# A change to a kernel

A Trainium2 kernel in Tile. Each change is traced through the code before it is run; then its result is given, and at the end why.

## The inputs

From the reference program:

~~~python
D_MODEL = 2048
BATCH = 1
SEQ = 256
DEPTH = 1
CHUNK = 64
N_HEADS_M = 4
HEAD_DIM_M = 256
D_M = N_HEADS_M * HEAD_DIM_M
N_HEADS_SB = 8
HEAD_DIM_SB = 128
D_SB = N_HEADS_SB * HEAD_DIM_SB
CONV_W = 4
D_FF = 5632
D_PLE = 256
Q_BLOCK = 128
ALPHA = (2.0 * DEPTH) ** 0.25
BETA = (8.0 * DEPTH) ** -0.25
LN_EPS = 1e-5
NEG_BIG = -1e30
F_BIAS_LO = 3.0
F_BIAS_HI = 6.0
IN_COLS = 4 * D_M + 2 * N_HEADS_M + 3 * D_SB + 2 * D_MODEL
kernel_name = "hybrid_mlstm_stickbreaking_macaron_deepnorm"
_drawn_inputs = setup_inputs
def setup_inputs(seed: int = 0) -> dict:
    key = jax.random.key(seed)
    ks = jax.random.split(key, 24)
    f32 = jnp.float32
    def nrm(k, shape, scale):
        return jax.random.normal(k, shape, f32) * scale
    col_scale = jnp.concatenate([
        jnp.ones((2 * D_M,), f32), jnp.full((D_M,), BETA, f32),
        jnp.ones((D_M + 2 * N_HEADS_M + 2 * D_SB,), f32), jnp.full((D_SB,), BETA, f32),
        jnp.ones((2 * D_MODEL,), f32)])
    f_bias = jnp.linspace(F_BIAS_LO, F_BIAS_HI, N_HEADS_M, dtype=f32)
    b_gates_m = jnp.concatenate([nrm(ks[5], (DEPTH, N_HEADS_M), 0.1),
                                 f_bias[None, :] + nrm(ks[6], (DEPTH, N_HEADS_M), 0.1)], axis=-1)
    return {
        "x": nrm(ks[0], (BATCH, SEQ, D_MODEL), 1.0),
        "p": nrm(ks[1], (DEPTH, BATCH, SEQ, D_PLE), 1.0),
        "ffn1_w1": nrm(ks[2], (DEPTH, D_MODEL, D_FF), D_MODEL ** -0.5),
        "ffn1_w3": nrm(ks[3], (DEPTH, D_MODEL, D_FF), D_MODEL ** -0.5),
        "ffn1_w2": nrm(ks[4], (DEPTH, D_FF, D_MODEL), BETA * D_FF ** -0.5),
        "ln1_g": 1.0 + nrm(ks[7], (DEPTH, D_MODEL), 0.02),
        "ln1_b": nrm(ks[8], (DEPTH, D_MODEL), 0.02),
        "w_in": nrm(ks[9], (DEPTH, D_MODEL, IN_COLS), D_MODEL ** -0.5) * col_scale,
        "b_gates_m": b_gates_m,
        "conv_m": nrm(ks[10], (DEPTH, CONV_W, 2 * D_M), CONV_W ** -0.5),
        "norm_m": 1.0 + nrm(ks[11], (DEPTH, D_M), 0.02),
        "w_up_m": nrm(ks[12], (DEPTH, D_M, D_MODEL), BETA * D_M ** -0.5),
        "w_up_sb": nrm(ks[13], (DEPTH, D_SB, D_MODEL), BETA * D_SB ** -0.5),
        "w_out": nrm(ks[14], (DEPTH, D_MODEL, D_MODEL), BETA * D_MODEL ** -0.5),
        "ln2_g": 1.0 + nrm(ks[15], (DEPTH, D_MODEL), 0.02),
        "ln2_b": nrm(ks[16], (DEPTH, D_MODEL), 0.02),
        "ffn2_w1": nrm(ks[17], (DEPTH, D_MODEL, D_FF), D_MODEL ** -0.5),
        "ffn2_w3": nrm(ks[18], (DEPTH, D_MODEL, D_FF), D_MODEL ** -0.5),
        "ffn2_w2": nrm(ks[19], (DEPTH, D_FF, D_MODEL), BETA * D_FF ** -0.5),
        "ln3_g": 1.0 + nrm(ks[20], (DEPTH, D_MODEL), 0.02),
        "ln3_b": nrm(ks[21], (DEPTH, D_MODEL), 0.02),
        "w_ple_gate": nrm(ks[22], (DEPTH, D_MODEL, D_MODEL), D_MODEL ** -0.5),
        "w_ple_proj": nrm(ks[23], (DEPTH, D_PLE, D_MODEL), D_PLE ** -0.5),
    }
def setup_inputs(seed=0):
    import zlib
    import numpy as np
    out = dict(_drawn_inputs(seed))
    spreads = {}
    factors = {'ln1_g': 3.088,
     'ln1_b': 2.885,
     'norm_m': 8.0,
     'ln2_g': 3.022,
     'ln2_b': 3.196,
     'ln3_g': 3.201,
     'ln3_b': 3.073}
    for name, (base, spread) in spreads.items():
        noise = np.random.default_rng([zlib.crc32(name.encode()), seed]).standard_normal(out[name].shape)
        drawn = base * np.exp(spread * noise) if base else spread * noise
        out[name] = jnp.asarray(drawn.astype(out[name].dtype))
    for name, factor in factors.items():
        out[name] = (out[name] * factor).astype(out[name].dtype)
    return out
~~~

## The kernel

This version passes the check below. Parts that the changes do not touch are left out, as marked.

~~~python
import heapq
from contextlib import ExitStack
import concourse.bass as bass
import concourse.tile as tile
from concourse import mybir
from concourse._compat import with_exitstack
F32 = mybir.dt.float32
F32R = mybir.dt.float32r
ACT = mybir.ActivationFunctionType
ALU = mybir.AluOpType
P = 128
S = 256
TT = S // P
D = 2048
FF = 5632
HM, DM = 4, 256
HS, DS = 8, 128
PLE = 256
ALPHA = 2.0 ** 0.25
EPS = 1e-5
COL = 512
PAGES = 44
TEMP_BUFS = 6
RAW_FFN, RAW_MIX, RAW_EDGE = 9, 5, 4
SPLIT_FFN, SPLIT_MIX, SPLIT_EDGE = 7, 6, 11
EDGE = 6
PSUM_BUFS = 8
SKEW = 6
WARM = 5
WARM2 = 2
TURN_GAP = 3.4
DELAY = {
    "after": 14.0, "form": 18.0, "ln_turn": 5.0, "ln_step": 1.7, "h": 8.0, "silu": 6.0, "late": 9.0, "rest": 1.2, "mt": 3.2,
    "sbt": 4.6, "g0": 3.0, "g1": 4.0, "g2": 12.0, "cv0": 1.0, "cv1": 3.5, "cv2": 1.3,
    "m0": 3.0, "m1": 0.6, "m2": 0.6, "m3": 4.6, "m4": 4.6, "s0": 6.6, "s1": 6.7, "s2": 5.0,
}
class Sched:
    def __init__(self):
        self.now = 0.0
        self.heap = []
        self.count = 0
        self.slots = []
    def spawn(self, gen, delay=0.0):
        self.count += 1
        heapq.heappush(self.heap, (self.now + delay, self.count, gen))
    def spaced(self, gen, delay, gap):
        due = self.now + delay
        for t in sorted(self.slots):
            if abs(t - due) < gap - 1e-9:
                due = t + gap
        self.slots = [t for t in self.slots if t > self.now - gap] + [due]
        self.spawn(gen, due - self.now)
    def step(self):
        due, _, gen = heapq.heappop(self.heap)
        try:
            delay = next(gen)
        except StopIteration:
            return
        self.count += 1
        heapq.heappush(self.heap, (max(due, self.now) + delay, self.count, gen))
    def run(self):
        while self.heap and self.heap[0][0] <= self.now + 1e-9:
            self.step()
    def until(self, ready):
        while not ready():
            assert self.heap, "nothing left to run"
            self.step()
class ActT:
    def __init__(self, alloc, forms=None):
        self.alloc = alloc
        self.forms, self.whole = forms, {}
        self.tiles = {}
        self.left = {}
    def get(self, c, tt):
        if (c, tt) not in self.tiles:
            self.tiles[c, tt] = self.alloc()
            self.left[c, tt] = 4
        return self.tiles[c, tt]
    def mark(self, c, tt, n):
        self.left[c, tt] -= n
    def ready(self, c, tt):
        return self.left.get((c, tt)) == 0
class Raw:
    def __init__(self, src, cols, plus=None):
        self.src, self.cols, self.plus, self.tile = src, cols, plus, None
class Weight:
    def __init__(self, raw, loads, frees, make=None, after=None):
        self.raw, self.loads, self.frees, self.make, self.after = raw, loads, frees, make, after
        self.cols, self.uses, self.index, self.made = raw.cols, 0, None, False
class Unit:
    def __init__(self, tile, tt, acc, act, chunk, sub, start, stop, done):
        self.tile, self.cols, self.tt, self.acc = tile, tile.cols, tt, acc
        self.act, self.chunk, self.sub = act, chunk, sub
        self.start, self.stop, self.done = start, stop, done
        tile.uses += 1
class Boundary:
    def __init__(self, mixer):
        self.mixer = mixer
def weave(main, side):
    n = sum(isinstance(u, Unit) for u in main)
    out, at, seen = [], 0, 0
    for u in main:
        out.append(u)
        if isinstance(u, Unit):
            seen += 1
            while at < len(side) and at * n < seen * len(side):
                out.append(side[at])
                at += 1
    return out
def flat(pairs):
    return [u for p in pairs for u in p]
def skewed(pairs):
    return [p[0] for p in pairs] + [p[1] for p in pairs]
@with_exitstack
def kernel_body(
    ctx: ExitStack,
    tc: tile.TileContext,
    x, p, ffn1_w1, ffn1_w3, ffn1_w2, ln1_g, ln1_b, w_in, b_gates_m, conv_m, norm_m,
    w_up_m, w_up_sb, w_out, ln2_g, ln2_b, ffn2_w1, ffn2_w3, ffn2_w2, ln3_g, ln3_b,
    w_ple_gate, w_ple_proj, out,
):
# ... lines 122 to 125 left out
    consts = ctx.enter_context(tc.tile_pool(name="consts", bufs=1))
    res_pool = ctx.enter_context(tc.tile_pool(name="res", bufs=1))
    page_pool = ctx.enter_context(tc.tile_pool(name="page", bufs=PAGES))
    temp_pool = ctx.enter_context(tc.tile_pool(name="temp", bufs=TEMP_BUFS))
    small = ctx.enter_context(tc.tile_pool(name="small", bufs=4))
    ps_pool = ctx.enter_context(tc.tile_pool(name="ps", bufs=PSUM_BUFS, space=bass.MemoryType.PSUM))
    ctx.enter_context(tc.manual_schedule())
    sched = Sched()
    temps = [0]
    def temp():
        sched.until(lambda: temps[0] < TEMP_BUFS)
        temps[0] += 1
        return temp_pool.tile([P, COL], F32, name="temp", tag="temp")
    def drop(n=1):
        temps[0] -= n
    def misc(shape):
        return ps_pool.tile(shape, F32, name="ms", tag="ps")
    def big(shape=(P, 1024)):
        return page_pool.tile(list(shape), F32, name="big", tag="page")
    def act_tile():
        return page_pool.tile([P, 2, 4, P], F32R, name="actT", tag="page")
    tables = {ACT.Silu: "silu_and_others", ACT.Sigmoid: "sigmoid_and_others", ACT.Sqrt: "sqrt_and_others",
              ACT.Exp: "natural_log_exp_and_others", ACT.Ln: "natural_log_exp_and_others"}
    table = [None]
    def use_table(func):
        if func in tables and tables[func] != table[0]:
            table[0] = tables[func]
            nc.scalar.preload_act_table_set(table[0])
    def activate(out, in_, func, **kw):
        use_table(func)
        nc.scalar.activation(out, in_, func, **kw)
    ones = consts.tile([P, P], F32, name="ones")
    nc.vector.memset(ones[:], 1.0)
    ident = consts.tile([P, P], F32, name="ident")
    nc.gpsimd.affine_select(ident[:], ones[:], pattern=[[-1, P]], compare_op=ALU.is_equal,
                            fill=0.0, base=0, channel_multiplier=1)
    eps = consts.tile([P, 1], F32, name="eps")
    nc.vector.memset(eps[:], EPS)
    xres = [res_pool.tile([P, D], F32, name=f"xres{t}") for t in range(TT)]
    def load_x(c, t):
        cs = slice(c * COL, (c + 1) * COL)
        nc.sync.dma_start(out=xres[t][:, cs], in_=x[t * P:(t + 1) * P, cs])
    tri = consts.tile([P, P], F32, name="tri")
    nc.gpsimd.affine_select(tri[:], ones[:], pattern=[[-1, P]], compare_op=ALU.is_ge,
                            fill=0.0, base=0, channel_multiplier=1)
    def split_psum(hi, lo, ps):
        nc.scalar.copy(hi, ps)
        nc.vector.tensor_tensor(out=lo, in0=ps, in1=hi, op=ALU.subtract)
    def transposed(src, act, c, t):
        ps = misc([P, 4, P])
        for k in range(4):
            nc.tensor.transpose(ps[:, k], src[:, k * P:(k + 1) * P], ident[:])
        dst = act.get(c, t)
        nc.scalar.copy(dst[:, 0], ps[:])
        if act.forms:
            if c not in act.whole:
                act.whole[c] = big()
            nc.scalar.copy(act.whole[c][:, t * COL:(t + 1) * COL], ps.rearrange("q k s -> q (k s)"))
        nc.vector.tensor_tensor(out=dst[:, 1], in0=ps[:], in1=dst[:, 0], op=ALU.subtract)
        act.mark(c, t, 4)
        if act.forms and all(act.ready(c, h) for h in range(TT)):
            sched.spawn(form_turn(act, c), DELAY["form"] + 5.0 * c)
    def form_turn(act, c):
        a = [act.whole[c][:, t * COL:(t + 1) * COL] for t in range(TT)]
        s12, s34 = temp(), temp()
        l, r = slice(0, 2 * P), slice(2 * P, 4 * P)
        nc.vector.tensor_tensor(out=s12[:, l], in0=a[1][:, r], in1=a[1][:, l], op=ALU.subtract)
        nc.vector.scalar_tensor_tensor(out=s12[:, r], in0=s12[:, l], scalar=-1.0, in1=a[0][:, l],
                                       op0=ALU.mult, op1=ALU.subtract)
        nc.vector.tensor_tensor(out=s34[:, l], in0=a[0][:, l], in1=a[1][:, l], op=ALU.subtract)
        nc.vector.tensor_tensor(out=s34[:, r], in0=a[0][:, r], in1=s12[:, r], op=ALU.add)
        yield 4.0
        for h, src in enumerate((s12, s34)):
            dst = act.forms.get(c, h)
            split_psum(dst[:, 0], dst[:, 1], src.rearrange("q (k s) -> q k s", s=P))
            drop()
            act.forms.mark(c, h, 4)
    def rows_of(w, r, col0, cols):
        return Raw(w[r:r + 2 * P, col0:col0 + cols].rearrange("(k p) c -> p k c", p=P), cols)
    def plain(raw):
        return Weight(raw, [raw], [raw])
    def group(w, rows, col0, cols, act, done):
        accs = [{} for _ in range(TT)]
        pairs = []
        for i, r in enumerate(rows):
            tile = plain(rows_of(w, r, col0, cols))
            pairs.append([Unit(tile, t, accs[t], act, r // COL, r % COL // P,
                               i == 0, i == len(rows) - 1, done) for t in range(TT)])
        return pairs
    def seven(wa, wb, rows, col0, cols, act, done):
        n = rows // (4 * P)
        accs = {m: {} for m in range(1, 8)}
        def unit(m, i, tile, src, half, sub):
            return Unit(tile, half, accs[m], src, i, sub, i == 0, i == n - 1, lambda ps, t, m=m: done(m, ps))
        def plus(out, a, b):
            def make():
                nc.vector.tensor_tensor(out=out.tile[:, :, :cols], in0=a.tile[:, :, :cols], in1=b.tile[:, :, :cols],
                                        op=ALU.add)
            return make
        units = []
        for m, sub in ((1, 0), (2, 2)):
            for i in range(n):
                units.append(unit(m, i, plain(rows_of(wa, (4 * i + sub) * P, col0, cols)), act, 0, sub))
        for i in range(n):
            b11, b12, b22, b21 = (rows_of(w, (4 * i + sub) * P, col0, cols)
                                  for w, sub in ((wa, 0), (wb, 0), (wb, 2), (wa, 2)))
            t1 = Raw(b12.src, cols, b11.src)
            t3, add = (Raw(b12.src, cols, b22.src), None) if i % 2 else (b12, plus(b12, b12, b22))
            first = Weight(t1, [t1], [])
            units += [
                unit(5, i, first, act.forms, 0, 0),
                unit(7, i, Weight(t3, [t3, b22], [t3], add), act.forms, 1, 0),
                unit(6, i, Weight(t1, [], [], plus(t1, t1, b22), first), act.forms, 0, 2),
                unit(4, i, Weight(b21, [b21], [t1, b21], plus(b21, t1, b21)), act, 1, 2),
                unit(3, i, Weight(b22, [], [b22]), act.forms, 1, 2),
            ]
        return units
    program = []
    def boundary(mixer):
        program.append(Boundary(mixer))
    class Norm:
        def __init__(self, g, b, act, after):
            self.g_in, self.b_in, self.act, self.after = g, b, act, after
            self.stats, self.half = {}, {}
        def load(self):
            use_table(ACT.Sqrt)
            self.g, self.b = [big(), big()], [big(), big()]
            for k in range(2):
                ks = slice(k * 1024, (k + 1) * 1024)
                nc.sync.dma_start(out=self.g[k][:], in_=self.g_in[ks].partition_broadcast(P))
                nc.sync.dma_start(out=self.b[k][:], in_=self.b_in[ks].partition_broadcast(P))
        def chunk(self, t, c):
            if t not in self.stats:
                self.stats[t] = small.tile([P, 4, 6], F32, name="stats", tag="stats")
            nc.vector.bn_stats(out=self.stats[t][:, c], in_=xres[t][:, c * COL:(c + 1) * COL])
            if c == 3:
                sched.spawn(self.finish(t))
        def finish(self, t):
            mv = small.tile([P, 2], F32, name="mv", tag="mv")
            nc.vector.bn_aggr(out=mv[:], in_=self.stats[t][:])
            rstd = small.tile([P, 1], F32, name="rstd", tag="rstd")
            activate(rstd[:], mv[:, 1:2], ACT.Sqrt, bias=eps[:, 0:1])
            nc.vector.reciprocal(out=rstd[:], in_=rstd[:])
            for c in range(4):
# ... lines 270 to 276 left out
                yield DELAY["ln_step"]
        def turn(self, t, c):
            xs = xres[t][:, c * COL:(c + 1) * COL]
            transposed(xs, self.act, c, t)
            if self.after:
                yield DELAY["after"]
                self.after(xs)
            return
            yield
    def scaled(xs):
        nc.gpsimd.tensor_scalar(out=xs, in0=xs, scalar1=ALPHA, scalar2=None, op0=ALU.mult)
    def ffn(w1, w3, w2, act, norm, skew=True, ahead=()):
        n = FF // COL
        hT = ActT(act_tile)
        def turn(src, c, t):
            transposed(src, hT, c, t)
            drop()
            return
            yield
        def up(c):
            s = {}
            def gate(ps, t):
                s[t] = temp()
                activate(s[t][:], ps, ACT.Silu)
            def hidden(ps, t):
                nc.vector.tensor_tensor(out=s[t][:], in0=ps, in1=s[t][:], op=ALU.mult)
                sched.spaced(turn(s[t], c, t), DELAY["h"] + 2.0 * t, TURN_GAP)
            return group(w1, range(0, D, 2 * P), c * COL, COL, act, gate), group(w3, range(0, D, 2 * P), c * COL, COL, act, hidden)
        def up7(c):
            r, held = {}, {}
            def both(out, a, b, op):
                nc.vector.tensor_tensor(out=out, in0=a, in1=b, op=op)
            def done(m, ps):
                held[m] = ps
                if m == 1:
                    r["u"] = temp()
                    nc.scalar.copy(r["u"][:], ps)
                elif m == 2:
                    r["g0"] = temp()
                    both(r["g0"][:], ps, r["u"][:], ALU.add)
                    sched.spawn(silu(r["g0"]), DELAY["silu"])
                elif m == 6:
                    u, v, z = r["u"], temp(), temp()
                    both(u[:], ps, u[:], ALU.add)
                    both(v[:], held[5], u[:], ALU.add)
                    r["v"], r["z"] = v, z
                    sched.spawn(rest(), DELAY["rest"])
                elif m == 4:
                    sched.until(lambda: "rest" in r)
                    both(r["u"][:], ps, r["u"][:], ALU.add)
                    sched.spawn(silu(r["u"]), DELAY["silu"])
                elif m == 3:
                    both(r["v"][:], ps, r["v"][:], ALU.subtract)
                    sched.spawn(late(r["u"], r["v"], r["z"], r["g0"]), DELAY["late"])
            def rest():
                both(r["u"][:], held[7], r["u"][:], ALU.add)
                both(r["z"][:], held[5], r["u"][:], ALU.add)
                r["rest"] = True
                return
                yield
            def silu(x):
                activate(x[:], x[:], ACT.Silu)
                return
                yield
            def late(u, v, z, g0):
                both(v[:], v[:], g0[:], ALU.mult)
                nc.vector.scalar_tensor_tensor(out=z[:], in0=z[:], scalar=-1.0, in1=u[:], op0=ALU.mult, op1=ALU.mult)
                drop(2)
                sched.spaced(turn(v, c, 0), DELAY["h"], TURN_GAP)
                sched.spaced(turn(z, c, 1), DELAY["h"] + 2.0, TURN_GAP)
                return
                yield
            return seven(w1, w3, D, c * COL, COL, act, done)
        def down(*chunks):
            pairs = []
            for g in range(D // COL):
                def add(ps, t, g=g):
                    xs = xres[t][:, g * COL:(g + 1) * COL]
                    nc.vector.scalar_tensor_tensor(out=xs, in0=ps, scalar=0.5, in1=xs,
                                                   op0=ALU.mult, op1=ALU.add)
                    if n - 1 in chunks:
                        norm.chunk(t, g)
                pairs += group(w2, [c * COL + r for c in chunks for r in (0, 2 * P)], g * COL, COL, hT, add)
            return pairs
        gate, hidden = zip(*(up(c) for c in (0, 3, 6, 9)))
        program.extend((skewed(gate[0][:SKEW]) if skew else flat(gate[0][:SKEW])) + flat(gate[0][SKEW:]))
        rest, tail = down(8, 9), down(10)
        main = flat(hidden[0] + gate[1] + down(0) + hidden[1] + down(1) + gate[2] + down(2, 3)
                    + hidden[2] + down(4) + gate[3] + down(5, 6) + hidden[3] + down(7) + rest[:8])
        program.extend(main[:8] + weave(main[8:], [u for c in (1, 2, 4, 5, 7, 8, 10) for u in up7(c)]))
        program.append(norm.load)
        program.extend(ahead)
        program.extend(flat(rest[8:]) + flat(tail[:-SKEW]) + skewed(tail[-SKEW:]))
        boundary(True)
    xT = ActT(act_tile, ActT(act_tile))
    def start(c, t):
        xs = xres[t][:, c * COL:(c + 1) * COL]
        transposed(xs, xT, c, t)
        scaled(xs)
        return
        yield
    x1T = ActT(act_tile)
    norm1 = Norm(ln1_g[0], ln1_b[0], x1T, None)
    ffn(ffn1_w1[0], ffn1_w3[0], ffn1_w2[0], xT, norm1, skew=False, ahead=[lambda: mixer_setup()])
    st = {}
    flags = set()
    def mixer_setup():
        st["sel"] = big()[0:HM, 0:HM * P].rearrange("q (h s) -> q h s", s=P)
        nc.vector.memset(st["sel"], 1.0)
        nc.gpsimd.affine_select(st["sel"], st["sel"], pattern=[[-1, HM], [0, P]], compare_op=ALU.is_equal,
                                fill=0.0, base=0, channel_multiplier=1)
        raw = temp()
        nc.sync.dma_start(out=raw[0:64, 0:P], in_=conv_m[0].rearrange("j (b q) -> (j b) q", q=P))
        st["cw"] = small.tile([P, 64], F32, name="cw", bufs=1)
        st["bi"] = small.tile([HM, 1], F32, name="bi", bufs=1)
        st["bf"] = small.tile([HM, 1], F32, name="bf", bufs=1)
# ... lines 393 to 395 left out
        def later():
            yield 4.0
            ps = misc([P, 64])
            nc.tensor.transpose(ps[:], raw[0:64, 0:P], ident[0:64, 0:64])
            nc.vector.tensor_copy(out=st["cw"][:], in_=ps[:])
            drop()
            flags.add("cw")
        sched.spawn(later())
    def wait(*names):
        while not all(f in flags for f in names):
            yield 0.6
    sq0 = 2 * DM * HM + 2 * DM * HM + 2 * HM
    def sb_columns(ps, t, first, count):
        for which in range(3):
            lo, hi = max(first, 8 * which), min(first + count, 8 * which + 8)
# ... lines 411 to 425 left out
        ps = misc([P, 4, P])
# ... lines 427 to 441 left out
    def gates_done(ps, t):
        stage_g[t] = small.tile([P, 2 * HM], F32, name="gst", tag="gst", bufs=2)
        nc.scalar.copy(stage_g[t][:], ps[:, 0:2 * HM])
        sb_columns(ps[:, 2 * HM:], t, 0, 2)
        if t == TT - 1:
            sched.spawn(gates(), DELAY["g0"])
    def gates():
        ps = misc([HM, 2, S])
# ... lines 450 to 458 left out
        activate(sp, sp, ACT.Exp, scale=-1.0)
        activate(sp, sp, ACT.Ln, bias=ones[0:HM, 0:1])
# ... lines 461 to 470 left out
        ps = misc([P, 2, TT, HM])
        for k, src in enumerate((ig, sp)):
            for t in range(TT):
                nc.tensor.transpose(ps[:, k, t], src[:, t * P:(t + 1) * P], ident[0:HM, 0:HM])
        st["a"] = small.tile([P, TT, HM], F32, name="aT", bufs=1)
        st["em"] = small.tile([P, TT, HM], F32, name="em", bufs=1)
# ... lines 477 to 479 left out
    def qk_done(which, g):
        stage = {}
        def done(ps, t):
            stage[t] = temp()
            nc.scalar.copy(stage[t][:], ps)
            if t == TT - 1:
                sched.spawn(conv(which, g, stage), DELAY["cv0"])
        return done
    def conv(which, g, stage):
        yield from wait("cw")
        for e in range(2):
# ... lines 491 to 496 left out
            if ("qk", h) not in st:
                st["qk", h] = page_pool.tile([P, 2, 2, S], F32, name="qk", tag="page")
# ... lines 499 to 513 left out
    def v_done(g):
        def done(ps, t):
            st["v", t, g] = big()[:, 0:2 * (DM + 1)].rearrange("q (h d) -> q h d", d=DM + 1)
            nc.vector.memset(st["v", t, g][:, :, DM:], 1.0)
            nc.scalar.copy(st["v", t, g][:, :, 0:DM], ps.rearrange("q (h d) -> q h d", d=DM))
            flags.add(("v", t, g))
        return done
    def load_norm_m():
        st["nm"] = big()
        nc.sync.dma_start(out=st["nm"][:], in_=norm_m[0].partition_broadcast(P))
    def mo_done(g):
        def done(ps, t):
            if ("mo", t) not in st:
                st["mo", t] = big()
            cs = slice(g * COL, (g + 1) * COL)
            activate(st["mo", t][:, cs], ps, ACT.Sigmoid)
            nc.gpsimd.tensor_tensor(out=st["mo", t][:, cs], in0=st["mo", t][:, cs],
                                    in1=st["nm"][:, cs], op=ALU.mult)
            flags.add(("mo", t, g))
        return done
    ymT, ysbT = ActT(act_tile), ActT(act_tile)
    def diag(tl):
        return tl[:, 0:512].rearrange("q (a s) -> q a s", s=S)[:, :, 0:P]
    def mlstm(h):
        yield from wait("gates", ("qk", 0, h), ("qk", 1, h), ("v", 0, h // 2), ("v", 1, h // 2))
        d = temp()
        ps = misc([P, S])
# ... lines 541 to 548 left out
        ps = misc([P, 3 * P])
# ... lines 550 to 556 left out
        mv = small.tile([P, TT, 2], F32, name="hmv", tag="hmv")
        r = small.tile([P, TT], F32, name="hr", tag="hr")
# ... lines 559 to 571 left out
        for t in range(TT):
            stats = small.tile([P, 6], F32, name="hst", tag="hst")
            nc.vector.bn_stats(out=stats[:], in_=hs[:, t])
            nc.vector.bn_aggr(out=mv[:, t], in_=stats[:])
        rstd = small.tile([P, TT, 1], F32, name="hrs", tag="hrs")
# ... lines 577 to 597 left out
        ps = misc([P, 3 * P])
# ... lines 599 to 611 left out
        ps = misc([P, 3 * P])
# ... lines 613 to 620 left out
        ps = misc([P, S])
# ... lines 622 to 629 left out
    def in_sequence(gens):
        for g in gens:
            yield from g
# ... lines 633 to 643 left out
    first = 2
# ... lines 645 to 653 left out
    gt = {}
    def gate_done(g, half):
        def done(ps, t):
            if (g, t) not in gt:
                gt[g, t] = big()
            activate(gt[g, t][:, half * COL:(half + 1) * COL], ps, ACT.Sigmoid)
        return done
    def up_done(g, half):
        def done(ps, t):
            a = gt[g, t][:, half * COL:(half + 1) * COL]
            nc.vector.tensor_tensor(out=a, in0=ps, in1=a, op=ALU.mult)
            if half:
                m = gt[g, t][:, 0:COL]
                nc.vector.tensor_tensor(out=m, in0=m, in1=a, op=ALU.add)
                if g == 3:
                    sched.spawn(merge_turn(g, t), DELAY["mt"])
        return done
    def merge_turn(g, t):
        transposed(gt[g, t], mergedT, g, t)
        return
        yield
    def branch(g, half):
        return flat(group(w_in, range(0, D, 2 * P), ga0 + half * D + g * COL, COL, x1T, gate_done(g, half)))
    def ups(g):
        return (flat(group(w_up_m, range(0, HM * DM, 2 * P), g * COL, COL, ymT, up_done(g, 0)))
                + flat(group(w_up_sb, range(0, HS * DS, 2 * P), g * COL, COL, ysbT, up_done(g, 1))))
# ... lines 680 to 687 left out
    def out_done(g):
        def done(ps, t):
            xs = xres[t][:, g * COL:(g + 1) * COL]
            nc.vector.scalar_tensor_tensor(out=xs, in0=xs, scalar=ALPHA, in1=ps, op0=ALU.mult, op1=ALU.add)
            norm2.chunk(t, g)
        return done
# ... lines 694 to 707 left out
    def load_p():
        for t in range(TT):
            raw = temp()
            nc.sync.dma_start(out=raw[:, 0:PLE], in_=p[t * P:(t + 1) * P])
            sched.spawn(turn_p(raw, t), 8.0)
    def turn_p(raw, t):
        ps = misc([P, 2, P])
        for k in range(2):
            nc.tensor.transpose(ps[:, k], raw[:, k * P:(k + 1) * P], ident[:])
        dst = pT.get(0, t)
        split_psum(dst[:, 0, 0:2], dst[:, 1, 0:2], ps[:])
        pT.mark(0, t, 4)
        drop()
        return
        yield
    def proj_done(g):
        def done(ps, t):
            if (g // 2, t) not in proj:
                proj[g // 2, t] = big()
            nc.scalar.copy(proj[g // 2, t][:, (g % 2) * COL:(g % 2 + 1) * COL], ps)
        return done
    def ple_done(c0, n):
        def done(ps, t):
            cs = slice(c0, c0 + n)
            y = temp()[:, :n]
            activate(y, ps, ACT.Sigmoid)
            nc.vector.tensor_tensor(out=y, in0=y, in1=proj[c0 // 1024, t][:, c0 % 1024:c0 % 1024 + n], op=ALU.mult)
            nc.vector.tensor_tensor(out=y, in0=y, in1=xres[t][:, cs], op=ALU.add)
            nc.sync.dma_start(out=out[t * P:(t + 1) * P, cs], in_=y)
            drop()
        return done
    at = len(program) - 24
    program.insert(at, load_p)
    for g in range(4):
        program.extend(flat(group(w_ple_proj[0], range(0, PLE, 2 * P), g * COL, COL, pT, proj_done(g))))
    for c0, n in ((0, COL), (512, COL), (1024, COL), (1536, 256), (1792, 256)):
        program.extend(flat(group(w_ple_gate[0], range(0, D, 2 * P), c0, n, x3T, ple_done(c0, n))))
    def warm(n):
        ps = misc([P, P])
        for _ in range(n):
            nc.tensor.matmul(ps[:], ones[:], ones[:], start=True, stop=True)
    warm(WARM)
    weights, edges = [], []
    for u in program:
        if isinstance(u, Boundary):
            edges.append((len(weights), u.mixer))
        elif isinstance(u, Unit) and u.tile.index is None:
            u.tile.index = len(weights)
            weights.append(u.tile)
    raws = [r for w in weights for r in w.loads]
    splits = {}
    pos = {"load": 0, "split": 0, "at": 0, "raw": 0}
    def limits(j):
        if any(-EDGE <= j - e < EDGE for e, _ in edges):
            return RAW_EDGE, SPLIT_EDGE
        mixer = [m for e, m in edges if e <= j][-1:] == [True]
        return (RAW_MIX, SPLIT_MIX) if mixer else (RAW_FFN, SPLIT_FFN)
    def pieces(j):
        return [slice(0, 1), slice(1, 2)] if j == 0 else [slice(0, 2)]
    def loads(most=len(raws)):
        while pos["load"] < most and pos["raw"] < (4 if pos["at"] < 6 else limits(pos["split"])[0]):
            j = pos["load"]
            r = raws[j]
            r.tile = page_pool.tile([P, 2, COL], F32, name="raw", tag="page")
            for ks in pieces(j):
                nc.sync.dma_start(out=r.tile[:, ks, :r.cols], in_=r.src[:, ks])
                if j == 0 and ks.start == 0:
                    load_x(0, 1)
            if r.plus is not None:
                nc.gpsimd.dma_start(out=r.tile[:, :, :r.cols], in_=r.plus, accum_op=ALU.add)
            pos["load"] += 1
            pos["raw"] += 1
    def make(j):
        if j >= len(weights):
            return
        w = weights[j]
        if w.after is not None and w.after.index >= pos["split"]:
            return
        if w.make and not w.made and all(r.tile is not None for r in w.loads):
            w.make()
            w.made = True
    def split_one():
        j = pos["split"]
        w = weights[j]
        make(j)
        assert w.made or not w.make
        r = w.raw.tile[:, :, :w.cols]
        splits[j] = [page_pool.tile([P, 2, COL], F32R, name="split", tag="page") for _ in range(2)]
        hi, lo = (h[:, :, :w.cols] for h in splits[j])
        for ks in pieces(j):
            nc.scalar.copy(hi[:, ks], r[:, ks])
            make(j + 1)
            if weights[min(j + 1, len(weights) - 1)].made or not weights[min(j + 1, len(weights) - 1)].make:
                make(j + 2)
            nc.vector.tensor_tensor(out=lo[:, ks], in0=r[:, ks], in1=hi[:, ks], op=ALU.subtract)
        pos["split"] += 1
        pos["raw"] -= len(w.frees)
        for r in w.frees:
            r.tile = None
        loads()
    def splits_due():
        most = pos["at"] + 3 if pos["at"] < 8 else len(weights)
        while pos["split"] < most and len(splits) < limits(pos["split"])[1]:
            split_one()
    for c in range(4):
# ... lines 813 to 815 left out
        for t in range(TT):
            if c:
                load_x(c, t)
            sched.spawn(start(c, t), max(0.01 * t, 5.2 * c + 1.3 * t - 2.6))
        loads(2 * c + 2)
    sched.run()
    split_one()
    sched.now = 0.02
# ... lines 824 to 826 left out
    for u in program:
        if isinstance(u, Boundary):
            continue
        if not isinstance(u, Unit):
            u()
            continue
        sched.until(lambda: u.act.ready(u.chunk, u.tt))
        j = u.tile.index
        pos["at"] = max(pos["at"], j)
        while pos["split"] <= j:
            split_one()
        if u.start:
            u.acc["ps"] = ps_pool.tile([P, COL], F32, name="mm", tag="ps")
        ps = u.acc["ps"][:, :u.cols]
        a, w = u.act.tiles[u.chunk, u.tt], splits[j]
        for k in range(2):
            hi, lo = a[:, 0, u.sub + k], a[:, 1, u.sub + k]
            first, last = u.start and k == 0, u.stop and k == 1
            nc.tensor.matmul(ps, hi, w[0][:, k, :u.cols], start=first, stop=False)
            nc.tensor.matmul(ps, hi, w[1][:, k, :u.cols], start=False, stop=False)
            nc.tensor.matmul(ps, lo, w[0][:, k, :u.cols], start=False, stop=last)
        sched.now += 6 * 0.2161 * u.cols / COL
        u.tile.uses -= 1
        if u.tile.uses == 0:
            splits.pop(j)
        if u.stop:
            u.done(ps, u.tt)
        sched.run()
        splits_due()
    assert not sched.heap and not temps[0]
_INS = ["x", "p", "ffn1_w1", "ffn1_w3", "ffn1_w2", "ln1_g", "ln1_b", "w_in", "b_gates_m", "conv_m", "norm_m",
        "w_up_m", "w_up_sb", "w_out", "ln2_g", "ln2_b", "ffn2_w1", "ffn2_w3", "ffn2_w2", "ln3_g", "ln3_b",
        "w_ple_gate", "w_ple_proj"]
_OUTS = [((1, S, D), "float32")]
def kernel(**inputs):
    import numpy as np
    import concourse.bacc as bacc
    from concourse.bass_utils import run_bass_kernel_spmd
    nc = bacc.Bacc("TRN2", target_bir_lowering=False, num_devices=1)
    arrays, args = {}, []
    for name in _INS:
        a = np.ascontiguousarray(inputs[name])
        arrays[f"in_{name}_dram"] = a
        args.append(nc.dram_tensor(f"in_{name}_dram", a.shape, mybir.dt.from_np(a.dtype), kind="ExternalInput").ap())
    for i, (shape, dtype) in enumerate(_OUTS):
        dt = mybir.dt.from_np(np.dtype(dtype))
        args.append(nc.dram_tensor(f"out_{i}_dram", shape, dt, kind="ExternalOutput").ap())
# ... lines 874 to 878 left out
~~~

## The check

Each version is built for the chip and then run in the instruction-level simulator with its race detector on. The run must end, and the outputs must be finite and agree with the reference within bounds. A version can fail by a data race, a semaphore race, a deadlock, NaN or inf, wrong values, a read of memory that it has not written, or a refusal by the build. The simulator fills memory that was never written with NaN and refuses most reads of bytes that still belong to an earlier tile. Tile gives a tile its slot at its first write; tiles of one tag take their slots in the order in which the code first writes them, while other ready work may be reordered; a deadlock over slots is found when the kernel is built.

## Change 1, to the kernel above

~~~diff
--- before.py
+++ after.py
@@ -21,12 +21,11 @@
 COL = 512
 PAGES = 44
 TEMP_BUFS = 6
-RAW_FFN, RAW_MIX, RAW_EDGE = 9, 5, 4
+RAW_FFN, RAW_MIX, RAW_EDGE = 12, 5, 4
 SPLIT_FFN, SPLIT_MIX, SPLIT_EDGE = 7, 6, 11
 EDGE = 6
-PSUM_BUFS = 8
+PSUM_BUFS = 6
 SKEW = 6
-WARM = 5
 WARM2 = 2
 TURN_GAP = 3.4
 DELAY = {
@@ -71,6 +70,7 @@
         self.forms, self.whole = forms, {}
         self.tiles = {}
         self.left = {}
+        self.users = {}
     def get(self, c, tt):
         if (c, tt) not in self.tiles:
             self.tiles[c, tt] = self.alloc()
@@ -78,6 +78,11 @@
         return self.tiles[c, tt]
     def mark(self, c, tt, n):
         self.left[c, tt] -= n
+    def planned(self, c, tt):
+        self.users[c, tt] = self.users.get((c, tt), 0) + 1
+    def used(self, c, tt):
+        self.users[c, tt] -= 1
+        return self.users[c, tt] == 0
     def ready(self, c, tt):
         return self.left.get((c, tt)) == 0
 class Raw:
@@ -87,12 +92,15 @@
     def __init__(self, raw, loads, frees, make=None, after=None):
         self.raw, self.loads, self.frees, self.make, self.after = raw, loads, frees, make, after
         self.cols, self.uses, self.index, self.made = raw.cols, 0, None, False
+        self.then = None
 class Unit:
     def __init__(self, tile, tt, acc, act, chunk, sub, start, stop, done):
         self.tile, self.cols, self.tt, self.acc = tile, tile.cols, tt, acc
         self.act, self.chunk, self.sub = act, chunk, sub
         self.start, self.stop, self.done = start, stop, done
+        self.onto = False
         tile.uses += 1
+        act.planned(chunk, tt)
 class Boundary:
     def __init__(self, mixer):
         self.mixer = mixer
@@ -104,7 +112,8 @@
         if isinstance(u, Unit):
             seen += 1
             while at < len(side) and at * n < seen * len(side):
-                out.append(side[at])
+                if side[at] is not None:
+                    out.append(side[at])
                 at += 1
     return out
 def flat(pairs):
@@ -129,7 +138,9 @@
     temp_pool = ctx.enter_context(tc.tile_pool(name="temp", bufs=TEMP_BUFS))
     small = ctx.enter_context(tc.tile_pool(name="small", bufs=4))
     ps_pool = ctx.enter_context(tc.tile_pool(name="ps", bufs=PSUM_BUFS, space=bass.MemoryType.PSUM))
+    seed_pool = ctx.enter_context(tc.tile_pool(name="seed", bufs=1, space=bass.MemoryType.PSUM))
     ctx.enter_context(tc.manual_schedule())
+    seeded = [seed_pool.tile([P, COL], F32, name=f"seeded{k}") for k in range(2)]
     sched = Sched()
     temps = [0]
     def temp():
@@ -142,7 +153,9 @@
         return ps_pool.tile(shape, F32, name="ms", tag="ps")
     def big(shape=(P, 1024)):
         return page_pool.tile(list(shape), F32, name="big", tag="page")
+    pages = [0]
     def act_tile():
+        pages[0] += 1
         return page_pool.tile([P, 2, 4, P], F32R, name="actT", tag="page")
     tables = {ACT.Silu: "silu_and_others", ACT.Sigmoid: "sigmoid_and_others", ACT.Sqrt: "sqrt_and_others",
               ACT.Exp: "natural_log_exp_and_others", ACT.Ln: "natural_log_exp_and_others"}
@@ -180,6 +193,7 @@
         if act.forms:
             if c not in act.whole:
                 act.whole[c] = big()
+                pages[0] += 1
             nc.scalar.copy(act.whole[c][:, t * COL:(t + 1) * COL], ps.rearrange("q k s -> q (k s)"))
         nc.vector.tensor_tensor(out=dst[:, 1], in0=ps[:], in1=dst[:, 0], op=ALU.subtract)
         act.mark(c, t, 4)
@@ -189,12 +203,13 @@
         a = [act.whole[c][:, t * COL:(t + 1) * COL] for t in range(TT)]
         s12, s34 = temp(), temp()
         l, r = slice(0, 2 * P), slice(2 * P, 4 * P)
-        nc.vector.tensor_tensor(out=s12[:, l], in0=a[1][:, r], in1=a[1][:, l], op=ALU.subtract)
-        nc.vector.scalar_tensor_tensor(out=s12[:, r], in0=s12[:, l], scalar=-1.0, in1=a[0][:, l],
+        nc.vector.tensor_tensor(out=s12[:, l], in0=a[1][:, l], in1=a[1][:, r], op=ALU.subtract)
+        nc.vector.tensor_tensor(out=s12[:, r], in0=s12[:, l], in1=a[0][:, l], op=ALU.subtract)
+        nc.vector.tensor_tensor(out=s34[:, l], in0=a[0][:, l], in1=a[1][:, l], op=ALU.subtract)
+        nc.vector.scalar_tensor_tensor(out=s34[:, r], in0=a[0][:, r], scalar=-1.0, in1=s12[:, r],
                                        op0=ALU.mult, op1=ALU.subtract)
-        nc.vector.tensor_tensor(out=s34[:, l], in0=a[0][:, l], in1=a[1][:, l], op=ALU.subtract)
-        nc.vector.tensor_tensor(out=s34[:, r], in0=a[0][:, r], in1=s12[:, r], op=ALU.add)
         yield 4.0
+        pages[0] -= 1
         for h, src in enumerate((s12, s34)):
             dst = act.forms.get(c, h)
             split_psum(dst[:, 0], dst[:, 1], src.rearrange("q (k s) -> q k s", s=P))
@@ -214,32 +229,40 @@
         return pairs
     def seven(wa, wb, rows, col0, cols, act, done):
         n = rows // (4 * P)
-        accs = {m: {} for m in range(1, 8)}
-        def unit(m, i, tile, src, half, sub):
-            return Unit(tile, half, accs[m], src, i, sub, i == 0, i == n - 1, lambda ps, t, m=m: done(m, ps))
-        def plus(out, a, b):
+        banks = {k: {} for k in "XEBW"}
+        def unit(m, i, tile, src, half, sub, bank, first):
+            u = Unit(tile, half, banks[bank], src, i, sub, first and i == 0, i == n - 1,
+                     lambda ps, t, m=m: done(m, banks))
+            u.onto = not first
+            return u
+        def quarter(w, i, sub):
+            return rows_of(w, (4 * i + sub) * P, col0, cols)
+        def grow(raw, src):
+            def load():
+                nc.gpsimd.dma_start(out=raw.tile[:, :, :cols], in_=src.src, accum_op=ALU.add)
+            return load
+        def plus(a, b):
             def make():
-                nc.vector.tensor_tensor(out=out.tile[:, :, :cols], in0=a.tile[:, :, :cols], in1=b.tile[:, :, :cols],
+                nc.vector.tensor_tensor(out=a.tile[:, :, :cols], in0=a.tile[:, :, :cols], in1=b.tile[:, :, :cols],
                                         op=ALU.add)
             return make
-        units = []
-        for m, sub in ((1, 0), (2, 2)):
-            for i in range(n):
-                units.append(unit(m, i, plain(rows_of(wa, (4 * i + sub) * P, col0, cols)), act, 0, sub))
+        one, five, six, two, four, rest = [], [], [], [], [], []
         for i in range(n):
-            b11, b12, b22, b21 = (rows_of(w, (4 * i + sub) * P, col0, cols)
-                                  for w, sub in ((wa, 0), (wb, 0), (wb, 2), (wa, 2)))
-            t1 = Raw(b12.src, cols, b11.src)
-            t3, add = (Raw(b12.src, cols, b22.src), None) if i % 2 else (b12, plus(b12, b12, b22))
-            first = Weight(t1, [t1], [])
-            units += [
-                unit(5, i, first, act.forms, 0, 0),
-                unit(7, i, Weight(t3, [t3, b22], [t3], add), act.forms, 1, 0),
-                unit(6, i, Weight(t1, [], [], plus(t1, t1, b22), first), act.forms, 0, 2),
-                unit(4, i, Weight(b21, [b21], [t1, b21], plus(b21, t1, b21)), act, 1, 2),
-                unit(3, i, Weight(b22, [], [b22]), act.forms, 1, 2),
-            ]
-        return units
+            t, b21 = quarter(wa, i, 0), quarter(wa, i, 2)
+            w1, w5, w6 = Weight(t, [t], []), Weight(t, [], []), Weight(t, [], [])
+            w1.then, w5.then = grow(t, quarter(wb, i, 0)), grow(t, quarter(wb, i, 2))
+            one.append(unit(1, i, w1, act, 0, 0, "X", True))
+            five.append(unit(5, i, w5, act.forms, 0, 0, "E", True))
+            six.append(unit(6, i, w6, act.forms, 0, 2, "B", False))
+            two.append(unit(2, i, Weight(b21, [b21], []), act, 0, 2, "X", False))
+            four.append(unit(4, i, Weight(t, [], [t, b21], plus(t, b21)), act, 1, 2, "E", False))
+            b12, b22 = quarter(wb, i, 0), quarter(wb, i, 2)
+            rest.append(unit(7, i, Weight(b12, [b12, b22], [b12], plus(b12, b22)), act.forms, 1, 0, "W", False))
+            rest.append(unit(3, i, Weight(b22, [], [b22]), act.forms, 1, 2, "B", False))
+        lead = two[:1]
+        for i in range(n):
+            lead += two[i + 1:i + 2] + four[i:i + 1]
+        return one + five + [None, None] + six + lead + rest
     program = []
     def boundary(mixer):
         program.append(Boundary(mixer))
@@ -303,47 +326,41 @@
                 sched.spaced(turn(s[t], c, t), DELAY["h"] + 2.0 * t, TURN_GAP)
             return group(w1, range(0, D, 2 * P), c * COL, COL, act, gate), group(w3, range(0, D, 2 * P), c * COL, COL, act, hidden)
         def up7(c):
-            r, held = {}, {}
+            s = {}
             def both(out, a, b, op):
                 nc.vector.tensor_tensor(out=out, in0=a, in1=b, op=op)
-            def done(m, ps):
-                held[m] = ps
-                if m == 1:
-                    r["u"] = temp()
-                    nc.scalar.copy(r["u"][:], ps)
+            def done(m, banks):
+                ps = {k: v["ps"][:] for k, v in banks.items() if v}
+                if m == 5:
+                    e = temp()
+                    nc.scalar.copy(e[:], ps["E"])
+                    banks["B"]["ps"], banks["W"]["ps"] = seeded
+                    both(banks["B"]["ps"][:], ps["X"], e[:], ALU.subtract)
+                    drop()
+                elif m == 6:
+                    nc.scalar.copy(banks["W"]["ps"][:], ps["B"])
+                elif m == 4:
+                    s[1] = temp()
+                    nc.scalar.copy(s[1][:], ps["E"])
                 elif m == 2:
-                    r["g0"] = temp()
-                    both(r["g0"][:], ps, r["u"][:], ALU.add)
-                    sched.spawn(silu(r["g0"]), DELAY["silu"])
-                elif m == 6:
-                    u, v, z = r["u"], temp(), temp()
-                    both(u[:], ps, u[:], ALU.add)
-                    both(v[:], held[5], u[:], ALU.add)
-                    r["v"], r["z"] = v, z
-                    sched.spawn(rest(), DELAY["rest"])
-                elif m == 4:
-                    sched.until(lambda: "rest" in r)
-                    both(r["u"][:], ps, r["u"][:], ALU.add)
-                    sched.spawn(silu(r["u"]), DELAY["silu"])
+                    s[0] = temp()
+                    sched.spawn(silu(s[0], ps["X"]), DELAY["silu"])
+                elif m == 7:
+                    both(s[1][:], ps["W"], s[1][:], ALU.add)
+                    sched.spawn(silu(s[1], s[1][:]), DELAY["silu"])
                 elif m == 3:
-                    both(r["v"][:], ps, r["v"][:], ALU.subtract)
-                    sched.spawn(late(r["u"], r["v"], r["z"], r["g0"]), DELAY["late"])
-            def rest():
-                both(r["u"][:], held[7], r["u"][:], ALU.add)
-                both(r["z"][:], held[5], r["u"][:], ALU.add)
-                r["rest"] = True
+                    nc.vector.scalar_tensor_tensor(out=s[0][:], in0=ps["B"], scalar=-1.0, in1=s[0][:],
+                                                   op0=ALU.mult, op1=ALU.mult)
+                    sched.spaced(turn(s[0], c, 0), DELAY["h"], TURN_GAP)
+                    sched.spawn(late(ps["W"]), DELAY["late"])
+            def silu(out, src):
+                activate(out[:], src, ACT.Silu)
                 return
                 yield
-            def silu(x):
-                activate(x[:], x[:], ACT.Silu)
-                return
-                yield
-            def late(u, v, z, g0):
-                both(v[:], v[:], g0[:], ALU.mult)
-                nc.vector.scalar_tensor_tensor(out=z[:], in0=z[:], scalar=-1.0, in1=u[:], op0=ALU.mult, op1=ALU.mult)
-                drop(2)
-                sched.spaced(turn(v, c, 0), DELAY["h"], TURN_GAP)
-                sched.spaced(turn(z, c, 1), DELAY["h"] + 2.0, TURN_GAP)
+            def late(w):
+                nc.vector.scalar_tensor_tensor(out=s[1][:], in0=w, scalar=-1.0, in1=s[1][:],
+                                               op0=ALU.mult, op1=ALU.mult)
+                sched.spaced(turn(s[1], c, 1), DELAY["h"], TURN_GAP)
                 return
                 yield
             return seven(w1, w3, D, c * COL, COL, act, done)
@@ -358,12 +375,11 @@
                         norm.chunk(t, g)
                 pairs += group(w2, [c * COL + r for c in chunks for r in (0, 2 * P)], g * COL, COL, hT, add)
             return pairs
-        gate, hidden = zip(*(up(c) for c in (0, 3, 6, 9)))
+        gate, hidden = zip(*(up(c) for c in (0, 5)))
         program.extend((skewed(gate[0][:SKEW]) if skew else flat(gate[0][:SKEW])) + flat(gate[0][SKEW:]))
         rest, tail = down(8, 9), down(10)
-        main = flat(hidden[0] + gate[1] + down(0) + hidden[1] + down(1) + gate[2] + down(2, 3)
-                    + hidden[2] + down(4) + gate[3] + down(5, 6) + hidden[3] + down(7) + rest[:8])
-        program.extend(main[:8] + weave(main[8:], [u for c in (1, 2, 4, 5, 7, 8, 10) for u in up7(c)]))
+        main = flat(hidden[0] + gate[1] + down(0) + down(1) + down(2) + down(3) + down(4) + hidden[1] + down(6) + down(5, 7))
+        program.extend(main[:8] + weave(main[8:] + flat(rest[:8]), [u for c in (1, 2, 3, 4, 6, 7, 8, 9, 10) for u in up7(c)]))
         program.append(norm.load)
         program.extend(ahead)
         program.extend(flat(rest[8:]) + flat(tail[:-SKEW]) + skewed(tail[-SKEW:]))
@@ -746,7 +762,9 @@
         ps = misc([P, P])
         for _ in range(n):
             nc.tensor.matmul(ps[:], ones[:], ones[:], start=True, stop=True)
-    warm(WARM)
+    for ps in seeded:
+        for k in range(4):
+            nc.tensor.matmul(ps[:, k * P:(k + 1) * P], ones[:], ones[:], start=k == 0, stop=k == 3)
     weights, edges = [], []
     for u in program:
         if isinstance(u, Boundary):
@@ -757,6 +775,9 @@
     raws = [r for w in weights for r in w.loads]
     splits = {}
     pos = {"load": 0, "split": 0, "at": 0, "raw": 0}
+    def mixing():
+        j = pos["split"]
+        return any(-EDGE <= j - e < EDGE for e, _ in edges) or [m for e, m in edges if e <= j][-1:] == [True]
     def limits(j):
         if any(-EDGE <= j - e < EDGE for e, _ in edges):
             return RAW_EDGE, SPLIT_EDGE
@@ -765,7 +786,8 @@
     def pieces(j):
         return [slice(0, 1), slice(1, 2)] if j == 0 else [slice(0, 2)]
     def loads(most=len(raws)):
-        while pos["load"] < most and pos["raw"] < (4 if pos["at"] < 6 else limits(pos["split"])[0]):
+        while (pos["load"] < most and pos["raw"] < (4 if pos["at"] < 6 else limits(pos["split"])[0])
+               and (mixing() or pages[0] + pos["raw"] + 2 * limits(pos["split"])[1] < PAGES)):
             j = pos["load"]
             r = raws[j]
             r.tile = page_pool.tile([P, 2, COL], F32, name="raw", tag="page")
@@ -800,6 +822,8 @@
             if weights[min(j + 1, len(weights) - 1)].made or not weights[min(j + 1, len(weights) - 1)].make:
                 make(j + 2)
             nc.vector.tensor_tensor(out=lo[:, ks], in0=r[:, ks], in1=hi[:, ks], op=ALU.subtract)
+        if w.then:
+            w.then()
         pos["split"] += 1
         pos["raw"] -= len(w.frees)
         for r in w.frees:
@@ -842,13 +866,15 @@
         for k in range(2):
             hi, lo = a[:, 0, u.sub + k], a[:, 1, u.sub + k]
             first, last = u.start and k == 0, u.stop and k == 1
-            nc.tensor.matmul(ps, hi, w[0][:, k, :u.cols], start=first, stop=False)
-            nc.tensor.matmul(ps, hi, w[1][:, k, :u.cols], start=False, stop=False)
-            nc.tensor.matmul(ps, lo, w[0][:, k, :u.cols], start=False, stop=last)
+            nc.tensor.matmul(ps, hi, w[0][:, k, :u.cols], start=first, stop=False, skip_group_check=u.onto)
+            nc.tensor.matmul(ps, hi, w[1][:, k, :u.cols], start=False, stop=False, skip_group_check=u.onto)
+            nc.tensor.matmul(ps, lo, w[0][:, k, :u.cols], start=False, stop=last, skip_group_check=u.onto)
         sched.now += 6 * 0.2161 * u.cols / COL
         u.tile.uses -= 1
         if u.tile.uses == 0:
             splits.pop(j)
+        if u.act.used(u.chunk, u.tt):
+            pages[0] -= 1
         if u.stop:
             u.done(ps, u.tt)
         sched.run()
~~~

### Trace

1. The diff, in order.
- Constants: `RAW_FFN` 9→12, `PSUM_BUFS` 8→6, `WARM` removed.
- `ActT.planned/used`, `Weight.then`, `Unit.onto`, `weave` skipping `None`: Python bookkeeping.
- `seed_pool`: two PSUM tiles `seeded0/1`, [128,512] fp32. `pages[0]` counts actT and `whole` tiles of tag "page".
- `form_turn`: new signs.
- `seven`: four accumulators X, E, B, W; `t` grows by GpSimd accumulate DMA; new unit order.
- `up7`: VectorE seeds B, ScalarE seeds W; new evacuations.
- `ffn`: nine `up7` chunks, two plain.
- `warm(WARM)` replaced by 4 matmuls per seeded tile.
- `loads`: page cap. `split_one`: `w.then()`. Main loop: `skip_group_check`, `used`.

2. PSUM space: tag "ps" has 6 banks, the seeds are 512×4 = 2048 B each, distinct names, one bank each; 6+2 = 8.

3. Algebra. A11, A12 = `a[0]` l, r; A21, A22 = `a[1]` l, r; B11, B21 = `wa` sub 0, 2; B12, B22 = `wb` sub 0, 2. Forms: (0,l) = A21−A22, (0,r) = A21−A22−A11, (1,l) = A11−A21, (1,r) = −A12−A21+A22+A11.
- X = A11B11 + A12B21 = gate, t=0.
- B seed = M1−M5; adding M6 = (A21−A22−A11)(B11+B12+B22) leaves (A21−A22−A11)B22 − A11B12. W copies this.
- B + M3 = −A11B12 − A12B22; `scalar=-1.0` in `m == 3` restores the sign.
- W + M7 = −A21B12 − A22B22; `late` negates it.
- E = M5 + A22(B11+B12+B22+B21) = A21B11 + A21B12 + A22B22 + A22B21; adding W gives A21B11 + A22B21 = gate, t=1.
All four products match.

4. Do matmuls add onto engine-written seeds, or overwrite them? The Trainium skill, "PSUM — Partial Sum Buffer", states that VectorE and ScalarE writes leave the written-bits alone, and warns that a seed survives only where the bit is set. Trip k=0 has `start=True`: it clears the bank's bits on all four quadrants and sets columns 0–127; k=1..3 set 128–511. Every later unit on B or W has `first` False, so `u.start` is False and no bit is cleared again. The seed is added to. X and E are likewise continued without `start` after their stop, bits still set in their own banks.

5. Operands. `both(B, ps["X"], e)` has one PSUM input and an fp32 PSUM output. `scalar.copy(W, ps["B"])` is fp32 PSUM to PSUM, different banks. `m == 7`, `m == 3` and `late` each have one PSUM input. The accumulate DMA is issued from GpSimd into SBUF, as the Trainium skill, "DMA: Bandwidth & Descriptors", requires. All legal.

6. Write before read, per chunk. Order: one0–3, five0–3, six0–3, two0, two1, four0, two2, four1, two3, four2, four3, then (7,3)×4.
- `banks["B"]["ps"]` and `banks["W"]["ps"]` are set at five3's stop, before six0; M1 is complete in X by then.
- W is written at six3's stop, before the first unit 7.
- `s[0]` is written by `silu` 6.0 after two3; ten units at 1.3 each pass before `m == 3` reads it.
- `s[1]`: copied at four3, added at `m == 7`, silu at +6, `late` at +1.3+9.
- Next chunk: B is rewritten 8 side units after `m == 3` read it. W is rewritten 12 side units (at least 15.6) later, after `late` at +9.
Each read is traced after its write, so Tile places the waits.

7. Is `t` changed too early, now that `after` is gone? `w1.then` fires at the end of one_i's split, after `lo` reads `t`; five_i splits later, and the same holds for `w5.then` and six_i. `make` looks two weights ahead. four0 is three or more places after six3 and writes t0. Its `loads=[]` passes trivially, so is `b21.tile` loaded? The earliest make of four3 is inside two3's split, where b21_3 is the tile being split and is only read. `plus(b12, b22)` is guarded by its `loads`. `frees` clear `t` only at four_i. No stale or early access.

8. Weave. `main[8:]` plus `rest[:8]` is 168+16 = 184 units; the side list is 9×30 = 270. Chunks 1, 2, 3, 4, 6, 7, 8, 9, 10 end at main units 21, 41, 62, 82, 103, 123, 144, 164, 184. Their first `down` reads fall at 40, 56, 72, 88, 120, 140, 168, 172, and the tail. hidden[1] ends at 119, chunk 5 is read at 136. Every `sched.until` has its turn spawned.

9. Can `loads` starve a split, leaving `w.raw.tile` None? The cap reads pages + raw < 30. pages = 8 xT + 8 forms + hT. hT peaks at 6 (chunks 5, 6, 7, then 5, 7, 8; chunks 5 and 7 finish at 163 and 167, as chunk 9 arrives near 167 and 170), so raw may reach 8. The most held is t0–3, b21_0, b21_1 = 6, plus one main raw = 7. The limit of 4 applies for `at < 6` and within 6 of an edge; `up7` starts at weight 13 and ends 16 before the boundary. It fits, by one. The boundary ahead of the second `ffn` is left out.

10. Temps: gate[1] holds 2 from main 22 to about 122, `s[0]` and `s[1]` 2, `e` 1: five of 6.

11. Slots of "ps" in the FFN: X, E, two main accumulators and a transpose tile make 5 of 6. The mixer's `misc` lifetimes (conv, gates, mlstm, stick, sb_turn) are left out, so the effect of 6 banks there cannot be traced.

12. Slots of "page". With 18 pages and raw 12 the cap admits 18+12+14 = 44. An hT tile turned afterwards makes the count 45 until a main weight's split frees a raw, since one/five/six free none. Is that a cycle? After a unit that pops its split, the turn runs at 42, giving 43; the next split takes `hi` at 44 and `lo` waits on VectorE. The next single-use unit already has its split and its act tile, and its matmuls release two pages. Its bank is free by step 11. The one VectorE-fed case, six0, has its seed traced in `done`, ahead of `splits_due`. The wait resolves. At the closing edge, 8 raw + 22 split + 6 hT + 5 uncounted `big` = 41.

13. Removed blocks: `warm(WARM)` carried no data; `rest()` and its `until` ordered only tiles that are gone; `warm` itself stays defined.

14. Weighing. No certain fault was found. Possible, in order: a slot deadlock from the page count touching 45 or from 6 banks in the unprinted mixer, then a refusal at build. The riskiest new access is accumulation onto the seeded banks, closed by `start=k == 0` covering all 512 columns and `first and i == 0` never being true for B and W. The version is expected to pass.

Verdict before the run: it passes the check (chance of passing: 60 in 100).

### Result

The version passed the check. It also gave the right result on a Trainium2 chip.

## Why change 1 passed

A near version deadlocked:

~~~text
DeadlockException: Deadlock detected!
Tile split_3451 (needed by I-3453, InstTensorTensor from kernel.py::804) is waiting for a slot of tag 'page' of pool 'page' (bufs=44); all of that tag's slots are held by actT_113, actT_132, actT_171, actT_188, actT_2271, actT_234, actT_2354, actT_257, actT_2833, actT_291, actT_2913, actT_2976, actT_3015, actT_314, actT_3394, actT_424, actT_427, actT_499, actT_502, actT_602, actT_605, actT_636, actT_639, raw_3083, raw_3095, raw_3115, raw_3142, raw_3202, raw_3214, raw_3232, raw_3244, raw_3296, raw_3351, raw_3402, raw_3436, split_3398, split_3399, split_3411, split_3412, split_3422, split_3423,  [cut]
[cut]
~~~

From that version to this one (the hunks that bear on the fault; 5 others are left out):

~~~diff
--- before.py
+++ after.py
@@ -72,4 +71,5 @@
         self.tiles = {}
         self.left = {}
+        self.users = {}
     def get(self, c, tt):
         if (c, tt) not in self.tiles:
@@ -79,4 +79,9 @@
     def mark(self, c, tt, n):
         self.left[c, tt] -= n
+    def planned(self, c, tt):
+        self.users[c, tt] = self.users.get((c, tt), 0) + 1
+    def used(self, c, tt):
+        self.users[c, tt] -= 1
+        return self.users[c, tt] == 0
     def ready(self, c, tt):
         return self.left.get((c, tt)) == 0
@@ -94,5 +99,7 @@
         self.act, self.chunk, self.sub = act, chunk, sub
         self.start, self.stop, self.done = start, stop, done
+        self.onto = False
         tile.uses += 1
+        act.planned(chunk, tt)
 class Boundary:
     def __init__(self, mixer):
@@ -145,5 +154,7 @@
     def big(shape=(P, 1024)):
         return page_pool.tile(list(shape), F32, name="big", tag="page")
+    pages = [0]
     def act_tile():
+        pages[0] += 1
         return page_pool.tile([P, 2, 4, P], F32R, name="actT", tag="page")
     tables = {ACT.Silu: "silu_and_others", ACT.Sigmoid: "sigmoid_and_others", ACT.Sqrt: "sqrt_and_others",
@@ -183,4 +194,5 @@
             if c not in act.whole:
                 act.whole[c] = big()
+                pages[0] += 1
             nc.scalar.copy(act.whole[c][:, t * COL:(t + 1) * COL], ps.rearrange("q k s -> q (k s)"))
         nc.vector.tensor_tensor(out=dst[:, 1], in0=ps[:], in1=dst[:, 0], op=ALU.subtract)
@@ -198,4 +210,5 @@
                                        op0=ALU.mult, op1=ALU.subtract)
         yield 4.0
+        pages[0] -= 1
         for h, src in enumerate((s12, s34)):
             dst = act.forms.get(c, h)
@@ -364,10 +378,10 @@
         gate, hidden = zip(*(up(c) for c in (0, 5)))
         program.extend((skewed(gate[0][:SKEW]) if skew else flat(gate[0][:SKEW])) + flat(gate[0][SKEW:]))
-        rest, tail = down(9), down(10)
-        main = flat(hidden[0] + down(0) + down(1) + gate[1] + down(2) + hidden[1] + down(3, 4) + down(5, 6) + down(7, 8))
-        program.extend(main[:8] + weave(main[8:], [u for c in (1, 2, 3, 4, 6, 7, 8, 9, 10) for u in up7(c)]))
+        rest, tail = down(8, 9), down(10)
+        main = flat(hidden[0] + gate[1] + down(0) + down(1) + down(2) + down(3) + down(4) + hidden[1] + down(6) + down(5, 7))
+        program.extend(main[:8] + weave(main[8:] + flat(rest[:8]), [u for c in (1, 2, 3, 4, 6, 7, 8, 9, 10) for u in up7(c)]))
         program.append(norm.load)
         program.extend(ahead)
-        program.extend(flat(rest) + flat(tail[:-SKEW]) + skewed(tail[-SKEW:]))
+        program.extend(flat(rest[8:]) + flat(tail[:-SKEW]) + skewed(tail[-SKEW:]))
         boundary(True)
     xT = ActT(act_tile, ActT(act_tile))
@@ -760,4 +776,7 @@
     splits = {}
     pos = {"load": 0, "split": 0, "at": 0, "raw": 0}
+    def mixing():
+        j = pos["split"]
+        return any(-EDGE <= j - e < EDGE for e, _ in edges) or [m for e, m in edges if e <= j][-1:] == [True]
     def limits(j):
         if any(-EDGE <= j - e < EDGE for e, _ in edges):
@@ -768,5 +787,6 @@
         return [slice(0, 1), slice(1, 2)] if j == 0 else [slice(0, 2)]
     def loads(most=len(raws)):
-        while pos["load"] < most and pos["raw"] < (4 if pos["at"] < 6 else limits(pos["split"])[0]):
+        while (pos["load"] < most and pos["raw"] < (4 if pos["at"] < 6 else limits(pos["split"])[0])
+               and (mixing() or pages[0] + pos["raw"] + 2 * limits(pos["split"])[1] < PAGES)):
             j = pos["load"]
             r = raws[j]
@@ -847,11 +867,13 @@
             hi, lo = a[:, 0, u.sub + k], a[:, 1, u.sub + k]
             first, last = u.start and k == 0, u.stop and k == 1
-            nc.tensor.matmul(ps, hi, w[0][:, k, :u.cols], start=first, stop=False)
-            nc.tensor.matmul(ps, hi, w[1][:, k, :u.cols], start=False, stop=False)
-            nc.tensor.matmul(ps, lo, w[0][:, k, :u.cols], start=False, stop=last)
+            nc.tensor.matmul(ps, hi, w[0][:, k, :u.cols], start=first, stop=False, skip_group_check=u.onto)
+            nc.tensor.matmul(ps, hi, w[1][:, k, :u.cols], start=False, stop=False, skip_group_check=u.onto)
+            nc.tensor.matmul(ps, lo, w[0][:, k, :u.cols], start=False, stop=last, skip_group_check=u.onto)
         sched.now += 6 * 0.2161 * u.cols / COL
         u.tile.uses -= 1
         if u.tile.uses == 0:
             splits.pop(j)
+        if u.act.used(u.chunk, u.tt):
+            pages[0] -= 1
         if u.stop:
             u.done(ps, u.tt)
~~~

The tightest place is tag "page" with `PAGES = 44`. The change raises `RAW_FFN` to 12 and keeps each `t` alive across four weights. Tile gives a slot at the first write, so a write that finds every slot held by tiles whose readers cannot run until that write has run is a deadlock at build.

The near version's message shows this: `split_3451`, needed by the `tensor_tensor` I-3453 (likely the `lo` write of `split_one`), waits on "page". The holders listed before the cut include 23 actT and 12 raw tiles. A full set of 7 splits adds 14 pages, and 23+12+14 = 49 exceeds 44. That version had only the `limits(...)[0]` cap. No program was built, so nothing reached a chip.

This version adds `pages[0] + pos["raw"] + 2 * limits(pos["split"])[1] < PAGES`. With 23 actT tiles raw stops at 7, and 23+7+14 = 44. `planned`, `used` and the `pages[0]` updates feed that count. The reordered `main` changes how long hT tiles live. Either change alone: not run.

The second risk is the seeds. The Trainium skill, "PSUM — Partial Sum Buffer", states that engine writes leave the written-bits unchanged. The four matmuls with `start=k == 0` set all 512 columns, and B and W units never start a group.

The trace in hindsight. Steps 9 and 12 decided it: they tested the page cap, the line the near version lacked. Step 4 closed the seeds.

- Step 8, "end at main units 21, 41, 62, 82, 103, 123, 144, 164, 184": six of these are one too high. `weave` places `side[at]` once `at * n < seen * len(side)`, and a chunk's last unit has `at` = 29, 59, and so on to 269, so the chunks end after 20, 41, 61, 82, 102, 122, 143, 163 and 184 main units. Each chunk still ends before its first `down` read.
- Step 9, "`up7` starts at weight 13": `gate[0]` takes weights 0 to 7 and `main[:8]` weights 8 to 11. The next main unit is weight 12, and one0 is weight 13, so this holds.

Steps 9 and 11 rested on left-out lines. The pass settles both: six banks of "ps" serve the mixer, and the page count does not lock.

To carry over. When a change lengthens tile lifetimes or raises a prefetch limit in a shared tag, add the live tiles of every kind at the peak against `bufs`, and find the line that throttles allocation. For a PSUM bank seeded by VectorE or ScalarE, check that matmuls set its written-bits first and that no later `start` clears them.
